# A change to a kernel

A Trainium2 kernel in raw Bass. Each change is traced through the code before it is run; then its result is given, and at the end why.

## The inputs

From the reference program:

~~~python
D_MODEL = 1024
BATCH = 1
SEQ = 256
DEPTH = 2
N_A_LAYERS = DEPTH // 2
N_B_LAYERS = DEPTH - N_A_LAYERS
D_FF = 2816
RWKV_HEAD = 64
RWKV_HEADS = D_MODEL // RWKV_HEAD
LORA_DECAY = 64
LORA_AAA = 64
LORA_GATE = 160
RWKV_LN_EPS = 64e-5
N_SHIFT_MIX = 6
DIFF_HEAD = 64
DIFF_HEADS = D_MODEL // (2 * DIFF_HEAD)
DIFF_V_HEAD = 2 * DIFF_HEAD
Q_BLOCK = 128
NORM_EPS = 1e-6
SUBLN_EPS = 1e-5
DEPTH_2 = 1
CHUNK = 64
HEAD_DIM = 64
RMS_EPS = 1e-6
NEG_INF = -1e30
SWA_Q_HEADS = 8
SWA_KV_HEADS = 2
SWA_GROUP = SWA_Q_HEADS // SWA_KV_HEADS
SWA_WINDOW = 128
SWA_WINDOW_CHUNKS = SWA_WINDOW // CHUNK
SWA_KEYS = (SWA_WINDOW_CHUNKS + 1) * CHUNK
SWA_WIDTH = SWA_Q_HEADS * HEAD_DIM
SWA_KV_WIDTH = SWA_KV_HEADS * HEAD_DIM
SB_HEADS = 8
SB_WIDTH = SB_HEADS * HEAD_DIM
SB_BLOCK = 128
N_BRANCHES = 2
IN_WIDTH = SWA_WIDTH + 2 * SWA_KV_WIDTH + 3 * SB_WIDTH + N_BRANCHES * D_MODEL
PEER_HEADS = 8
PEER_N_KEYS = 128
PEER_N_EXPERTS = PEER_N_KEYS * PEER_N_KEYS
PEER_QUERY_DIM = 256
def setup_inputs(seed=0):
    out = dict(first_inputs(seed))
    for name, value in second_inputs(seed + 1).items():
        if name != "x":
            out[name + "_2"] = value
    return out
def setup_inputs(seed=0):
    import zlib
    import numpy as np
    out = dict(_drawn_inputs(seed))
    spreads = {}
    factors = {'mix_norm': 2.719,
     'rwkv_w1': 4.083,
     'rwkv_w2': 4.118,
     'rwkv_a0': 2.799,
     'rwkv_k_k': 5.094,
     'rwkv_k_a': 4.238,
     'rwkv_ln_g': 4.64,
     'rwkv_ln_b': 3.757,
     'kv_norm': 3.61,
     'k_norm': 4.727,
     'diff_q_norm': 4.956,
     'diff_subln': 5.141,
     'mix_norm_gain_2': 3.862,
     'gate_bias_2': 2.985,
     'swa_q_gain_2': 8.0,
     'swa_k_gain_2': 8.0,
     'swa_sinks_2': 6.143,
     'ffn_norm_gain_2': 15.98}
    for name, (base, spread) in spreads.items():
        noise = np.random.default_rng([zlib.crc32(name.encode()), seed]).standard_normal(out[name].shape)
        drawn = base * np.exp(spread * noise) if base else spread * noise
        out[name] = jnp.asarray(drawn.astype(out[name].dtype))
    for name, factor in factors.items():
        out[name] = (out[name] * factor).astype(out[name].dtype)
    return out
~~~

## The kernel

This version passes the check below. Parts that the changes do not touch are left out, as marked.

~~~python
import math
from contextlib import ExitStack
import numpy as np
import concourse.bass as bass
import concourse.mybir as mybir
from concourse.alu_op_type import AluOpType as ALU
F32 = mybir.dt.float32
F32R = mybir.dt.float32r
U32 = mybir.dt.uint32
BF16 = mybir.dt.bfloat16
ACT = mybir.ActivationFunctionType
AX = mybir.AxisListType
P = 128
T = 256
TB = T // P
D = 1024
KC = D // P
# ... lines 18 to 21 left out
RAW_SLOTS = 4
LINE = 16
SLOTS = 3
BANK = 512
# ... lines 26 to 40 left out
FFN_TILES = 3 * FC
# ... lines 42 to 46 left out
    out, at = {}, 0
# ... lines 48 to 51 left out
FIRST, N_TILES = offsets(STAGES)
# ... lines 53 to 88 left out
def fm(buffer):
    return buffer.rearrange("p (c t) -> p c t", t=T)
# ... lines 91 to 115 left out
def load_tile(k, n):
    sync, slot = k.sync, n % RAW_SLOTS
    if n >= RAW_SLOTS:
        last = n - RAW_SLOTS
        sync.wait_ge(*(k.tile_used.at(last) if unsplit(last) else low_made(k, last)))
# ... lines 121 to 164 left out
def bank(k, name, emptied, key):
    b = k.bank_order[k.bank_turn % len(k.bank_order)]
    k.bank_turn += 1
    if k.bank_emptied[b]:
        before, at = k.bank_emptied[b]
        k.tensor.wait_ge(*before.at(at))
    k.bank_emptied[b] = (emptied, key)
    k.bank_of[name] = b
    return k.psum[:, b, :]
def banks_in_turn(k):
    at = k.bank_turn % len(k.bank_order)
    return k.bank_order[at:] + k.bank_order[:at]
def keep_running(k, ps, n):
# ... lines 178 to 183 stand in the diff
    return k.psum[:, k.bank_of.get(name, 0), :]
def products(k, out, still, moving, first, last):
    k.tensor.matmul(out, still[0], moving[0], start=first, stop=False)
    k.tensor.matmul(out, still[0], moving[1], start=False, stop=False)
    return k.tensor.matmul(out, still[1], moving[0], start=False, stop=last)
def part(pair, *index):
    return (pair[0][index], pair[1][index])
EVERY = slice(None)
def block(tb):
# ... lines 193 to 205 stand in the diff
    return n
def tensor_features(k, stage, src, ready=None, fill=0):
    first, end = FIRST[stage]
    for g in range((end - first) // 2):
        ps = bank(k, (stage, g), k.features_out, (stage, g))
        keep_running(k, ps, 0 if g else fill)
        feature_major(k, ps[:, 0:T], src, ready)
        feature_major(k, ps[:, T:2 * T], src)
        ready = None
def tensor_tokens(k, stage, src, out, ready=None, chunks=KC, first=0, width=BANK, after={}):
    at, end = FIRST[stage]
    rows = TILE // width
    for g in range((end - at) * rows // chunks):
        ps = [bank(k, (stage, tb, g), out, (stage, tb, g)) for tb in range(TB)]
        for c0 in range(0, chunks, rows):
            n, pair = take(k)
            pair = tuple(t.rearrange("p (k n) -> p k n", k=rows) for t in pair)
            for tb in range(TB):
# ... lines 224 to 228 left out
                if tb == 0 and c0 + rows == chunks:
                    ins.then_inc(*k.bank_summed.mark((stage, tb, g)))
            ins.then_inc(*k.tile_used.mark(n))
        ready = None
        if g in after:
            after[g]()
def turn(k, ps, src, n=4):
    for c in range(n):
        ins = k.tensor.transpose(ps[:, c * P:(c + 1) * P], src[:, c * P:(c + 1) * P], k.ident)
# ... lines 238 to 241 left out
    after = NORMS[s]
    return k.x_loaded[tb].at("x") if after is None else k.x_updated.at((after, tb, half))
def scalar_norm(k, s, xn, whole, ahead, parts=True):
# ... lines 245 to 261 left out
def vector_norm(k, s, xn, whole, gain, ahead, parts=True):
# ... lines 263 to 311 left out
def root(k, tb):
# ... lines 313 to 323 left out
        ps = bank(k, ("x", s, c), k.h_low_made, (s, c))
# ... lines 325 to 359 left out
def pool_x(k, s):
    split_low_on_pool(k, FIRST[FIRST_STAGE.get(s, s)][0] + 2)
    for tb in range(TB):
        k.pool.wait_ge(*k.mean_made.at((s, tb)))
        k.pool.tensor_tensor(root(k, tb), root(k, tb), k.minus_half[:, 0:1], ALU.pow).then_inc(*k.root_made.mark((s, tb)))
def vector_diagonal(k, s, diagonal):
    for tb in range(TB):
        k.vector.wait_ge(*root_known(k, s, tb))
        k.vector.tensor_scalar(half_root(k, tb), root(k, tb), 0.5, None, ALU.mult)
        k.vector.tensor_scalar(diagonal[:, block(tb)], k.ident, root(k, tb), None, ALU.mult).then_inc(
            *k.root_spread.mark((s, "diagonal")))
def tensor_spread_root(k, s, ones, diagonal):
    ps = bank(k, (s, "root"), k.low_sum_out, (s, "root"))
    k.tensor.wait_ge(*k.root_spread.at((s, "diagonal")))
    k.tensor.matmul(ps[:, 0:T], ones, diagonal, start=True, stop=True).then_inc(*k.x_turned.mark((s, "root")))
def scalar_spread_root(k, s, dst):
    k.scalar.wait_ge(*k.x_turned.at((s, "root")))
    k.scalar.activation(dst, result(k, (s, "root"))[:, 0:T], ACT.Copy).then_inc(*k.low_sum_out.mark((s, "root")))
# ... lines 378 to 381 left out
def h_by_token(k, s):
    def ready(tb, c):
# ... lines 384 to 386 left out
def vector_add(k, stage, tile):
    vector = k.vector
    for g in range(2):
        split_low(k, tile(g) + SLOTS)
        for tb in range(TB):
            vector.wait_ge(*(k.tile_used.at(tile(g)) if tb else k.bank_summed.at((stage, tb, g))))
            xs = k.x[:, tb, half_of(g)]
            vector.tensor_tensor(xs, result(k, (stage, tb, g)), xs, ALU.add).then_inc(
                *k.x_updated.mark((stage, tb, g), (NAMED_AFTER[stage], tb, g)))
NAMED_AFTER = {"w_o": "rwkv", "diff_w_o": "diff", "w_out": "mix2"}
def tensor_ffn(k, s):
    tensor, r = k.tensor, k.room[s]
# ... lines 399 to 404 stand in the diff
            if k.bank_emptied[b]:
                before, key = k.bank_emptied[b]
                tensor.wait_ge(*before.at(key))
        tensor.wait_ge(*k.hidden_low_made.at((s, f)))
        for tb, half in ((0, 0), (1, 0), (0, 1), (1, 1)):
            still = part((r["hidden_high"], r["hidden_low"]), EVERY, f % 3, block(tb))
            ins = products(k, k.psum[:, 2 * tb + half, :], still, part(pair, EVERY, half_of(half)), f == 0, f == FC - 1)
            if f == FC - 1 and (tb, half) != (1, 1):
# ... lines 413 to 420 stand in the diff
            down(f - 1)
    for f in range(FC - 3, FC):
        down(f)
    for tb in range(TB):
# ... lines 425 to 427 left out
def scalar_ffn(k, s):
    scalar, r, base = k.scalar, k.room[s], FIRST[s][0]
    scalar_x(k, s, base + SLOTS)
    for f in range(FC):
        up = base + ffn_tile(f, "up")
# ... lines 433 to 437 left out
        scalar.wait_ge(*k.gate_summed.at((s, f)))
        scalar.activation(r["act"][:, f % 3, 1, :], r["act"][:, f % 3, 1, :], ACT.Silu).then_inc(*k.silu_made.mark((s, f)))
        split_high(k, up + SLOTS + 1)
        scalar.wait_ge(*k.hidden_made.at((s, f)))
# ... lines 442 to 446 left out
def vector_ffn(k, s):
# ... lines 448 to 451 left out
    for f in range(FC):
        up, n = base + ffn_tile(f, "up"), f % 3
        gate, up_sum = result(k, (s, f, "gate")), result(k, (s, f, "up"))
        split_low(k, up + SLOTS - 1)
        vector.wait_ge(*k.low_sum_out.at((s, "root")))
        vector.wait_ge(*k.tile_used.at(up - 1))
        vector.tensor_tensor(r["act"][:, n, 1, :], gate[:, 0:T], r["root"][:, :], ALU.mult).then_inc(
            *k.gate_summed.mark((s, f)))
        split_low(k, up + SLOTS)
        vector.wait_ge(*k.tile_used.at(up))
# ... lines 462 to 468 left out
    last = base + FFN_TILES - 1
    split_low(k, last + SLOTS - 1)
    for tb, half in ((0, 0), (1, 0), (0, 1), (1, 1)):
        vector.wait_ge(*(k.tile_used.at(last) if (tb, half) == (1, 1) else k.bank_summed.at((s, tb, half))))
# ... lines 473 to 519 left out
def sync_rwkv(k, when):
    sync, r, A = k.sync, k.room["rwkv"], k.A
    if when == "first":
        a, b = CONST_AT["headspread"]
        sync.wait_ge(*k.tile_used.at(FIRST["ffn00"][1] - 1))
        for name, dst, src in (
# ... lines 526 to 530 left out
            sync.dma_start(dst, src).then_inc(*k.loaded[name].mark(name, by=16))
# ... lines 532 to 539 left out
MIXED = {1: 0, 3: 1, 4: 0, 5: 2, 0: 1, 2: 0}
def tensor_rwkv(k):
    tensor, r = k.tensor, k.room["rwkv"]
    use_banks(k, range(8))
    tensor_norm(k, "rwkv", r["xn"])
# ... lines 545 to 549 left out
        ps = bank(k, name, k.lora_hidden, name)
        tensor.wait_ge(*k.mixed.at((n, 1)))
        for c in range(KC):
            ins = tensor.matmul(ps[0:width, 0:T], weights(c), r["whole"][MIXED[n]][:, c, :], start=(c == 0),
                                stop=(c == KC - 1))
        ins.then_inc(*k.lora_done.mark(name))
    tensor.wait_ge(*k.loaded["w_in"].at("w_in"))
    pair = (("lora_w", 3, slice(0, 64)), ("lora_a", 4, slice(64, P)))
    ps = [bank(k, name, k.lora_hidden, name) for name, _, _ in pair]
# ... lines 559 to 569 left out
        ps = [bank(k, (name, c), k.lora_out, (name, c)) for name, _, _ in pair]
# ... lines 571 to 575 left out
    ps = bank(k, "norms", k.key_norm, "largest")
# ... lines 577 to 579 left out
        ins = tensor.matmul(ps[0:HEADS, 0:T], r["sel"][:, c, :], r["square"][:, c * T:(c + 1) * T], start=(c == 0),
                            stop=(c == KC - 1))
# ... lines 582 to 596 left out
        ps = bank(k, ("spread", c), k.key_normed, c)
# ... lines 598 to 602 left out
        ps = bank(k, ("w_r", g), k.scaled, ("r", g))
# ... lines 604 to 612 left out
    for g in range(2):
        if g:
            tensor_bonus(k)
        ps = [bank(k, ("w_v", tb, g), k.v_out, ("w_v", tb, g)) for tb in range(TB)]
        for c0 in range(0, KC, 2):
# ... lines 618 to 621 left out
            for tb in range(TB):
                for c in range(2):
                    still, last = values[:, c0 + c, block(tb)], c0 + c == KC - 1
                    if c0 + c == 0:
                        tensor.matmul(ps[tb], still, tile[:, c, :], start=True, stop=False, skip_group_check=True)
                    else:
                        for cols in (slice(0, T), slice(T, 2 * T)):
                            ins = tensor.matmul(ps[tb][:, cols], still, tile[:, c, cols], start=False, stop=last,
# ... lines 630 to 635 stand in the diff
    ps = bank(k, "bonus", k.scaled, "bonus")
    tensor.wait_ge(*k.rk_made.at("rk"))
    tensor.wait_ge(*k.key_norm.at("bonus_sel"))
    for tb in range(TB):
# ... lines 640 to 644 left out
    tensor, r = k.tensor, k.room["rwkv"]
    for name, src in (("b", r["b_s"]), ("k", r["k_s"])):
# ... lines 647 to 651 left out
def tensor_w_o(k):
    tensor, first = k.tensor, FIRST["w_o"][0]
    early = {}
# ... lines 655 to 661 left out
    for g in range(2):
        ps = [bank(k, ("w_o", tb, g), k.x_updated, ("w_o", tb, g)) for tb in range(TB)]
        for c0 in range(0, KC, 2):
            if (g, c0) not in early:
                n, pair = take(k)
                early[g, c0] = n, tuple(t.rearrange("p (k n) -> p k n", k=2) for t in pair)
                last = pass_tile(ps[0], early[g, c0][1], 0, c0)
# ... lines 669 to 675 left out
            if c0 + 2 == KC:
                last.then_inc(*k.bank_summed.mark(("w_o", 0, g)))
# ... lines 678 to 681 left out
    ps = bank(k, ("turned y", tb, half), k.y_low_made, (tb, half))
# ... lines 683 to 686 left out
    tensor, r = k.tensor, k.room["rwkv"]
    for gg in range(2):
        ps = [bank(k, (kind, tb, 2 * gg + h), taken_out, (kind, tb, 2 * gg + h)) for h in range(2)]
# ... lines 690 to 695 left out
def tensor_inverses(k):
    tensor, r = k.tensor, k.room["rwkv"]
# ... lines 698 to 701 left out
    for tb in range(TB):
        ps = [bank(k, ("X5", tb, beta), out[tb], ("X5", tb, beta)) for beta in range(2)]
        for m in range(HEADS):
            q, cols = tb * HEADS + m, slice(m * SMALL, (m + 1) * SMALL)
            for beta in range(2):
                low, up = rows_of(2 * beta), rows_of(2 * beta + 1)
# ... lines 708 to 711 left out
    for tb in range(TB):
        ps = [bank(k, ("TIT5", tb, beta), out[tb], ("TIT5", tb, beta)) for beta in range(2)]
        inverse = bank(k, ("TI5", tb), out[tb], ("TI5", tb))
        tensor.wait_ge(*out[tb].at(("X5", tb, 1)))
        for m in range(HEADS):
            q, cols = tb * HEADS + m, slice(m * SMALL, (m + 1) * SMALL)
            for beta in range(2):
                low, up = rows_of(2 * beta), rows_of(2 * beta + 1)
                tensor.matmul(ps[beta][low, cols], X5[up, q, :], turned[up, :, q], start=True, stop=True)
            up = rows_of(1)
# ... lines 722 to 724 left out
    low, up = rows_of(0, 2), rows_of(2, 2)
# ... lines 726 to 734 left out
        ps = bank(k, ("X6", 0, half), out[0], ("X6", 0, half))
# ... lines 736 to 741 left out
        ps = bank(k, ("X6", 1, half), out[1], ("X6", 1, half)), bank(k, ("TIT6", 0, half), out[0], ("TIT6", 0, half))
# ... lines 743 to 750 left out
        ps = bank(k, ("TIT6", 1, half), out[1], ("TIT6", 1, half))
# ... lines 752 to 758 left out
def take_out_inverses(k, tb, copy):
# ... lines 760 to 764 left out
    for beta in range(2):
        up = rows_of(2 * beta + 1)
        copy(("X5", tb, beta), X5[up, all16, :], small(("X5", tb, beta), up))
    yield
    for beta in range(2):
        low, up = rows_of(2 * beta), rows_of(2 * beta + 1)
# ... lines 771 to 773 left out
    low, up = rows_of(0, 2), rows_of(2, 2)
# ... lines 775 to 783 left out
def tensor_scan(k):
    tensor, r = k.tensor, k.room["rwkv"]
# ... lines 786 to 789 left out
    def add(ps, half, term, first=False, last=False):
# ... lines 791 to 797 left out
    def w(tb, half):
        tensor.wait_ge(*k.masked.at(("MAK", tb, 2 * half + 1)))
        tensor.wait_ge(*k.v_out.at(("w_v", tb, half)))
        ps = per_head("w", tb, half)
# ... lines 802 to 805 left out
        add(ps, half, lambda n: (r["MAK"][tb][:, place(n), :], head_of(values[tb], n)), first=not tb, last=True).then_inc(
            *k.per_head_done.mark(("w", tb, half)))
    def u(tb, half):
        tensor.wait_ge(*k.per_head_out.at(("w", tb, half)))
        tensor.wait_ge(*inverse_out(k)[tb].at(("TIT6", tb, 1)))
        add(per_head("u", tb, half), half, lambda n: (r["TIT"][:, tb * HEADS + place(n), :], head_of(r["wbuf"], n)),
            first=True, last=True).then_inc(*k.per_head_done.mark(("u", tb, half)))
    def y_known(tb, half):
        tensor.wait_ge(*k.masked.at(("MRK", tb, 2 * half + 1)))
        ps = per_head("y", tb, half)
# ... lines 816 to 819 left out
    def y(tb, half, ps):
        tensor.wait_ge(*k.masked.at(("MRB", tb, 2 * half + 1)))
        tensor.wait_ge(*k.per_head_out.at(("u", tb, half)))
        add(ps, half, lambda n: (r["MRB"][tb][:, place(n), :], head_of(r["ubuf"], n)), last=True).then_inc(
            *k.per_head_done.mark(("y", tb, half)))
    def state():
        ps = bank(k, "state", k.state_made, "S0")
# ... lines 827 to 865 left out
def vector_rwkv(k):
# ... lines 867 to 874 left out
    def mix(n, half):
        whole, mu = r["whole"][MIXED[n]], col(k, "mu", n)
# ... lines 877 to 884 left out
        vector.tensor_tensor(to[1][:, chunks, :], r["whole"][MIXED[n]][:, chunks, :], to[0][:, chunks, :].bitcast(F32),
                             ALU.subtract).then_inc(*k.mix_low_made.mark((n, half)))
# ... lines 887 to 911 left out
        ins = vector.tensor_tensor_scan(r["sums"][:, cols], r["keep"], r["sig"][:, cols], 0.0, ALU.mult, ALU.add)
# ... lines 913 to 923 left out
    vector.wait_ge(*k.key_root.at("root"))
# ... lines 925 to 943 left out
    vector.scalar_tensor_tensor(out=a_s[:, :, 0], in0=a_s[:, :, 0], scalar=-1.0, in1=r["first"], op0=ALU.mult, op1=ALU.mult)
# ... lines 945 to 949 left out
        cols, ps = half_of(g), result(k, ("w_r", g))
# ... lines 951 to 961 left out
    vector.wait_ge(*k.mt_made.at("diagonal"))
    vector.wait_ge(*k.lora_done.at("lora_g2"))
    vector.transpose(r["blocks"], r["diagonal"].rearrange("p q t -> p t q")).then_inc(*k.small_turned.mark("blocks"))
    steps = vector_substitution(k)
    def substitute(n):
        for _ in range(n):
            next(steps)
# ... lines 969 to 974 stand in the diff
    vector, r, done = k.vector, k.room["rwkv"], k.inverse_made
    blocks, inverse = r["blocks"], r["inverse"]
    vector.wait_ge(*k.small_turned.at("blocks"))
    vector.wait_ge(*k.constant_made.at("unit"))
# ... lines 979 to 1021 left out
    S0, ps = r["S0"], result(k, "state")
# ... lines 1023 to 1121 left out
def scalar_rwkv(k):
# ... lines 1123 to 1128 left out
    def mix_high(n, half):
# ... lines 1130 to 1132 left out
        scalar.activation(to[0][:, chunks, :], r["whole"][MIXED[n]][:, chunks, :], ACT.Copy).then_inc(
# ... lines 1134 to 1137 left out
        ps = result(k, ("w_k", g))
# ... lines 1139 to 1168 left out
    scalar.activation(r["inverse_norm"], r["inverse_norm"], ACT.Sqrt).then_inc(*k.key_root.mark("root"))
# ... lines 1170 to 1174 left out
        ins = scalar.activation(r["rate"][:, c * T:(c + 1) * T], r["aT"][:, c, :], ACT.Identity,
                                scale=col(k, "k_a")[:, c:c + 1], bias=r["one_less_k_a"][:, c:c + 1])
# ... lines 1177 to 1202 left out
        ins = scalar.activation(r["diagonal"][rows, :, :], r["MT"][rows, :, rows], ACT.Copy)
    ins.then_inc(*k.mt_made.mark("diagonal"))
    for g in range(2):
# ... lines 1206 to 1209 left out
        if g == 0:
            scalar.wait_ge(*k.small_turned.at("TI"))
            for quarter in range(2):
                rows = rows_of(quarter)
# ... lines 1214 to 1219 stand in the diff
def scalar_head_squares(k, tb, half):
    scalar, r = k.scalar, k.room["rwkv"]
    if tb:
        scalar.wait_ge(*k.per_head_done.at(("y", tb, half)))
# ... lines 1224 to 1269 left out
def pool_rwkv(k):
# ... lines 1271 to 1281 left out
    pool.memset(inverse[:, 0:SMALL * SMALL:SMALL + 1], 1.0).then_inc(*k.constant_made.mark("unit"))
# ... lines 1283 to 1325 left out
def vector_scale_heads(k, buffer, ss, root, key, done, width=HD):
    k.vector.wait_ge(*root.at(key))
# ... lines 1328 to 1332 left out
    r.update(whole=fm(scratch[:, 0, :]), xn=tm(scratch[:, 1, :]), k_tok=tm(scratch[:, 2, :]), square=scratch[:, 0, 0:BANK],
             kT=fm(shared[:, 0, :]), v_tok=tm(shared[:, 1, :]))
# ... lines 1335 to 1339 left out
    tensor_x(k, "kv")
# ... lines 1341 to 1346 left out
def scalar_kv(k):
    scalar, r, first = k.scalar, k.room["kv"], FIRST["w_kv"][0]
    scalar_x(k, "kv", first + SLOTS)
    for g in range(4):
        last = first + 4 * g + 3
        split_high(k, last + SLOTS)
        scalar.wait_ge(*k.tile_used.at(last))
        for tb in range(TB):
            dst = (r["k_tok"] if g < 2 else r["v_tok"])[:, tb, half_of(g % 2)]
            scalar.wait_ge(*root_known(k, "kv", tb))
            scalar.activation(dst, result(k, ("w_kv", tb, g)), ACT.Copy, scale=root(k, tb)).then_inc(
                *k.kv_out.mark(("w_kv", tb, g)))
def vector_kv(k):
    vector, r, first = k.vector, k.room["kv"], FIRST["w_kv"][0]
# ... lines 1361 to 1396 left out
    r.update(whole=fm(u(0)), xn=tm(u(1)), q_tok=tm(u(1)), o_tok=tm(u(1)), square=u(2)[:, 0:BANK], qT=fm(u(4)),
             turned=lambda n: u(9)[:, (n % 4) * BANK:(n % 4) * BANK + BANK], work=lambda n: u(5 + n % 4), lam=u(3)[:, 0:4 * HD],
             pairs=u(3)[:, BANK:BANK + 2 * HD], sums=k.small[:, 16:18], neg_lam=k.small[:, 18:19],
             subln=k.small[:, 19:20], stat=lambda n: k.small[:, 128 + 8 * (n % 4):136 + 8 * (n % 4)])
# ... lines 1401 to 1410 left out
def sync_diff(k):
    sync, r, A = k.sync, k.room["diff"], k.A
    sync.wait_ge(*k.tile_used.at(FIRST["ffn10"][1] - 1))
# ... lines 1414 to 1418 left out
def tensor_diff(k):
    tensor, r = k.tensor, k.room["diff"]
    shared = k.room["kv"]
    tensor_x(k, "diff")
    first_q = FIRST["diff_w_q"][0]
    def query_tile(i, ps):
        g, c0 = i // 4, 2 * (i % 4)
        n, pair = take(k)
        pair = tuple(t.rearrange("p (k n) -> p k n", k=2) for t in pair)
        for tb in range(TB):
            for c in range(c0, c0 + 2):
                if tb == 0 and g == 0:
                    tensor.wait_ge(*k.h_low_made.at(("diff", c)))
# ... lines 1432 to 1446 left out
        ps = [bank(k, ("scores", n, m), k.softened, n) for m in range(2)]
# ... lines 1448 to 1462 left out
        ps = bank(k, ("turned", n), k.turned_out, n)
# ... lines 1464 to 1467 left out
        ps = bank(k, ("values", n), k.attended, n)
# ... lines 1469 to 1480 left out
        n, pair = take(k)
        pair = tuple(t.rearrange("p (k n) -> p k n", k=2) for t in pair)
# ... lines 1483 to 1491 left out
    ps = query_banks(0)
    for i in range(4):
        query_tile(i, ps)
    ps = query_banks(1)
# ... lines 1496 to 1529 left out
def scalar_diff(k):
    scalar, r, first = k.scalar, k.room["diff"], FIRST["diff_w_q"][0]
    scalar_x(k, "diff", first + SLOTS)
    def copy_queries(g):
        for tb in range(TB):
# ... lines 1535 to 1538 left out
            scalar.wait_ge(*root_known(k, "diff", tb))
            scalar.activation(r["piece"](tb, g), result(k, ("diff_w_q", tb, g)), ACT.Copy, scale=root(k, tb)).then_inc(
# ... lines 1541 to 1588 left out
    for last in (5, 7):
        split_high(k, out + last + SLOTS)
def vector_diff(k):
    vector, r, first = k.vector, k.room["diff"], FIRST["diff_w_q"][0]
# ... lines 1593 to 1596 left out
        ins = vector.tensor_scalar(r["slopes"][:, h, :], k.ident, 2.0 ** (-8.0 * (h + 1) / DH), None, ALU.mult)
# ... lines 1598 to 1703 left out
def mix2_rooms(k):
# ... lines 1705 to 1707 left out
    r.update(window=m[:, 0:3 * P], before=m[:, 3 * P:6 * P], before_neg=m[:, 6 * P:9 * P], bias=u(0), sinks=k.small[:, 16:24],
             ones=u(9)[:, 0:P], diagonal=u(9)[:, P:P + T], root=u(9)[:, P + T:P + 2 * T], q_a=tm(u(1))[:, :, 0:BANK],
# ... lines 1710 to 1735 left out
def sync_mix2(k):
    sync, r, A = k.sync, k.room["mix2"], k.A
    sync.wait_ge(*k.tile_used.at(FIRST["ffn11"][1] - 1))
# ... lines 1739 to 1744 left out
def tensor_mix2(k):
    tensor, r = k.tensor, k.room["mix2"]
    tensor_x(k, "mix2")
    tensor_tokens(k, "in_q_a", k.hT, k.tokens_copied, x_by_token(k, "mix2"))
    tensor_tokens(k, "in_kv_a", k.hT, k.tokens_copied, width=T)
    tensor_spread_root(k, "mix2", r["ones"], r["diagonal"])
    first = FIRST["in_qk_b"][0]
    for g in range(4):
        ps = bank(k, ("in_qk_b", g), k.features_out if g < 2 else k.ka_made, ("in_qk_b", g))
# ... lines 1754 to 1766 left out
        before, key = k.bank_emptied[b]
# ... lines 1768 to 1778 left out
        ps = [bank(k, ("scores2", n, h), k.scores_out, (2, n, h)) for h in range(2)]
# ... lines 1780 to 1787 left out
        ps = bank(k, ("turned2", n), k.turned_out if stick else k.window_turned_out, (2, n))
# ... lines 1789 to 1803 left out
    def gate(i):
# ... lines 1805 to 1816 left out
    def turn_y(name, last):
        for tb in range(TB):
            ps = bank(k, (name, tb), k.y2_low_made, (name, tb))
            tensor.wait_ge(*k.attended.at((2, last)))
            turn(k, ps, r[name][:, tb, :]).then_inc(*k.y2_turned.mark((name, tb)))
    def ready(name):
        return lambda tb, c: c or tensor.wait_ge(*k.y2_low_made.at((name, tb)))
    for step in range(units + 4):
# ... lines 1825 to 1837 left out
        if step in GATE_STEPS:
            gate(GATE_STEPS.index(step))
    for b in range(2):
        k.bank_emptied[b] = (k.gates_biased, (b, 3))
    turned_to = k.bank_turn % len(k.bank_order)
    use_banks(k, k.bank_order[turned_to:] + k.bank_order[:turned_to] + [0, 1])
# ... lines 1844 to 1849 stand in the diff
            tensor.wait_ge(*k.merged_made.at(("whole", tb, half)))
            turn(k, ps, r["merged"][:, tb, half_of(half)]).then_inc(*k.merged_turned.mark((tb, half)))
    def merged_ready(tb, c):
        if c % 4 == 0:
            tensor.wait_ge(*k.merged_low_made.at((tb, c // 4)))
    tensor_tokens(k, "w_out", k.hT, k.x_updated, merged_ready)
def scalar_mix2(k):
    scalar, r = k.scalar, k.room["mix2"]
    first = FIRST["in_q_a"][0]
    scalar_x(k, "mix2", first + SLOTS)
    def copied(stage, dst, width=BANK):
        last = FIRST[stage][1] - 1
        split_high(k, last + SLOTS)
        scalar.wait_ge(*k.tile_used.at(last))
        for tb in range(TB):
            scalar.wait_ge(*root_known(k, "mix2", tb))
            scalar.activation(dst[:, tb, :], result(k, (stage, tb, 0))[:, 0:width], ACT.Copy, scale=root(k, tb)).then_inc(
# ... lines 1867 to 1871 left out
    for g in range(2):
        split_high(k, first + 2 * g + 1 + SLOTS)
        scalar.wait_ge(*k.tile_used.at(first + 2 * g + 1))
        src = result(k, ("in_qk_b", g)).rearrange("p (c t) -> p c t", t=T)
        scalar.activation(r["qbT"][:, 2 * g:2 * g + 2, :], src, ACT.Copy, scale=HD ** -0.5).then_inc(
# ... lines 1877 to 1927 left out
    gates, up = FIRST["in_gates"][0], FIRST["up_sb"][0]
# ... lines 1929 to 1950 left out
    split_high(k, up + SLOTS + 1)
    y_high("ya")
    for tb in range(TB):
        sigmoid(3, tb)
    for g in range(2):
        split_high(k, up + SLOTS + 2 + g)
# ... lines 1957 to 1962 stand in the diff
                        k.merged_high_made)
    for g in range(2):
        split_high(k, FIRST["w_out"][0] + 4 * g + 3 + SLOTS)
def vector_mix2(k):
    vector, r = k.vector, k.room["mix2"]
    first = FIRST["in_q_a"][0]
    vector_x(k, "mix2", first + SLOTS)
    vector.memset(r["ones"], 1.0)
# ... lines 1971 to 1991 left out
    for g in range(4):
# ... lines 1993 to 1997 left out
        else:
# ... lines 1999 to 2004 left out
            vector.wait_ge(*k.low_sum_out.at(("mix2", "root")))
            vector.tensor_tensor(r["kbT"][:, 2 * tb:2 * tb + 2, :], result(k, ("in_qk_b", g)).rearrange(
                "p (c t) -> p c t", t=T), across(r["root"], 2), ALU.mult).then_inc(*k.ka_made.mark(("in_qk_b", g)))
# ... lines 2008 to 2077 left out
    gates, up = FIRST["in_gates"][0], FIRST["up_sb"][0]
# ... lines 2079 to 2102 left out
    for name, i in (("up_sb", 0), ("up_swa", 1)):
        for g in range(2):
            last = FIRST[name][0] + 2 * g + 1
            split_low(k, last + SLOTS)
            for tb in range(TB):
                to, gate = r["merged"][:, tb, half_of(g)], r["gates"][tb][:, half_of(2 - 2 * i + g)]
                vector.wait_ge(*k.tile_used.at(last))
                vector.wait_ge(*k.gates_made.at((tb, 2 - 2 * i + g)))
                if i:
                    vector.tensor_tensor(r["part"][2 * g + tb], result(k, (name, tb, g)), gate, ALU.mult).then_inc(
                        *k.merged_made.mark((name, tb, g)))
                    vector.wait_ge(*k.merged_made.now())
                    vector.tensor_tensor(to, to, r["part"][2 * g + tb], ALU.add).then_inc(*k.merged_made.mark(("whole", tb, g)))
                else:
# ... lines 2117 to 2122 stand in the diff
                       k.merged_low_made, (tb, half))
    vector_add(k, "w_out", lambda g: FIRST["w_out"][0] + 4 * g + 3)
def pool_mix2(k):
    r = k.room["mix2"]
    first = FIRST["in_q_a"][0]
    pool_x(k, "mix2")
# ... lines 2129 to 2136 left out
PARTS = 3
LOTS = T // LOT
PICKS_UNTIL = 8 * 7
def peer_rooms(k):
    r = k.room["peer"]
    active, picked, onehot = r["active"], r["picked"], r["onehot"]
    unit = lambda n: active[:, 8 * n:8 * n + 8, :].rearrange("p j t -> p (j t)")
    r.update(unit=unit, whole=fm(unit(2)), ones=unit(3)[:, 0:P], diagonal=unit(3)[:, P:P + T], root=unit(3)[:, P + T:P + 2 * T],
             keys=unit(7).rearrange("p (s k) -> p s k", k=KEYS),
             qT=active[:, 8 * 8:8 * 10, :], score=[unit(12 + tb).rearrange("p (s k) -> p s k", k=KEYS) for tb in range(TB)],
             numbers=r["numbers"][:, :].rearrange("p (k t) -> p k t", t=LOT),
             pair_numbers=k.unread[:, 0:2 * KEYS].rearrange("p (k t) -> p k t", t=2),
             few_numbers=k.unread[:, 2 * KEYS:2 * KEYS + TOP])
    r["pick"] = [peer_pick(unit(14 + tb), unit(10 + tb)) for tb in range(TB)]
    r["i_of"] = lambda q: picked[:, 0, lot_of(q)]
# ... lines 2152 to 2179 left out
def sync_peer(k):
    sync, r, A = k.sync, k.room["peer"], k.A
    sync.wait_ge(*k.tile_used.at(FIRST["w_out"][1] - 1))
    sync.dma_start(r["iota"], A["consts"][:, P:2 * P]).then_inc(*k.loaded["iota"].mark("iota", by=16))
    sync.dma_start(r["unit"](7), A["sub_keys"]).then_inc(*k.loaded["sub_keys"].mark("sub_keys", by=16))
# ... lines 2185 to 2194 left out
def tensor_peer(k):
# ... lines 2196 to 2198 left out
    def normed(c):
        if c % 4 == 0:
            tensor.wait_ge(*k.h_low_made.at(("peer", "normed", c // 4)))
# ... lines 2202 to 2212 left out
    def turn_picks(tb):
        ps = bank(k, ("picks", tb), k.picked_made, tb)
        w = r["pick"][tb]
        tensor.wait_ge(*k.picks_made.at(("gate", tb)))
# ... lines 2217 to 2259 left out
    for pair in range(PAIRS):
        for i in range(2):
# ... lines 2262 to 2264 left out
            for tb in range(TB):
                still = part(k.hT, EVERY, 2 * (pair % 3) + i, block(tb))
                for half in range(2):
                    ins = products(k, result(k, ("values", tb, half)), still, part(w, EVERY, half_of(half)),
                                   pair == 0 and i == 0, pair == PAIRS - 1 and i == 1)
                    if pair == PAIRS - 1 and i == 1 and (tb, half) != (1, 1):
                        ins.then_inc(*k.bank_summed.mark(("peer", tb, half)))
            ins.then_inc(*k.tile_used.mark(n))
def scalar_peer(k):
# ... lines 2274 to 2276 left out
    def normed_high(half):
        chunks = slice(4 * half, 4 * half + 4)
        scalar.wait_ge(*k.gain_applied.at(("peer", half)))
        scalar.activation(k.hT[0][:, chunks, :], r["whole"][:, chunks, :], ACT.Copy).then_inc(
            *k.h_high_made.mark(("peer", "normed", half)))
    def scores(h):
        scalar.wait_ge(*k.expert_scores_done.at(h))
        for tb in range(TB):
            scalar.wait_ge(*root_known(k, "peer", tb))
# ... lines 2286 to 2288 left out
    def gate(tb):
        w = r["pick"][tb]
        scalar.wait_ge(*k.picks_made.at(("shifted", tb)))
        scalar.activation(w["gate"], w["gate"], ACT.Exp).then_inc(*k.gate_exp.mark(tb))
# ... lines 2293 to 2303 left out
    def out(g):
# ... lines 2305 to 2308 left out
        else:
# ... lines 2310 to 2312 left out
            if g == 0:
                scalar.wait_ge(*k.h_low_made.at(("peer", "normed", 1)))
# ... lines 2315 to 2350 left out
def vector_peer(k):
# ... lines 2352 to 2357 left out
    def joined(half):
        vector.wait_ge(*k.h_low_made.at(("peer", KC - 1)))
# ... lines 2360 to 2362 left out
    def normed(half):
        vector.wait_ge(*k.low_sum_out.at(("peer", "root")))
        vector.wait_ge(*k.gain_applied.at(("peer", "joined", half)))
        vector.tensor_tensor(four_chunks(half, r["whole"]), four_chunks(half, r["whole"]), across(r["root"], 4),
                             ALU.mult).then_inc(*k.gain_applied.mark(("peer", half)))
    def normed_low(half):
        vector.wait_ge(*k.h_high_made.at(("peer", "normed", half)))
# ... lines 2370 to 2396 left out
    def pick(tb, step):
# ... lines 2398 to 2413 left out
        elif step < 16:
# ... lines 2415 to 2420 left out
            if part_of == 0:
                vector.wait_ge(*done.now())
                if half == 0:
                    vector.tensor_scalar(w["raw"], w["position"], by, None, op).then_inc(*done.mark())
                    vector.wait_ge(*done.now())
                    vector.tensor_copy(w["part"][side], w["raw"]).then_inc(*done.mark())
# ... lines 2427 to 2438 left out
        elif step == 17:
            vector.wait_ge(*k.gate_exp.at(tb))
            vector.tensor_reduce(w["total"], w["gate"], AX.X, ALU.add).then_inc(*done.mark())
# ... lines 2442 to 2444 left out
            vector.tensor_tensor(w["gate"], w["gate"], spread(w["total"], TOP), ALU.mult).then_inc(
                *done.mark(("gate", tb)))
        elif step == 19:
            vector.wait_ge(*k.picks_turned.at(tb))
            gate, numbers = result(k, ("picks", tb))[:, 0:P], result(k, ("picks", tb))[:, P:3 * P]
            part_of = [r["picked"][:, 2 + n, block(tb)] for n in range(PARTS)]
            rest = spare[:, 0:P]
            vector.tensor_copy(part_of[0], gate).then_inc(*k.picked_made.mark())
            vector.wait_ge(*k.picked_made.now())
            vector.tensor_tensor(rest, gate, part_of[0], ALU.subtract).then_inc(*k.picked_made.mark())
# ... lines 2455 to 2537 left out
    for tb in range(TB):
        for half in range(2):
            xs = k.x[:, tb, half_of(half)]
            vector.wait_ge(*(k.tile_used.at(N_TILES - 1) if (tb, half) == (1, 1) else k.bank_summed.at(("peer", tb, half))))
            vector.tensor_tensor(xs, result(k, ("values", tb, half)), xs, ALU.add).then_inc(
                *k.x_updated.mark(("peer", tb, half)))
def pool_peer(k):
    pool_x(k, "peer")
# ... lines 2546 to 2584 stand in the diff
    k.pool.wait_ge(*k.loaded["ident"].at("ident"))
    pool_x(k, "ffn00")
    pool_rwkv(k)
    pool_x(k, "ffn01")
    pool_kv(k)
    split_low_on_pool(k, FIRST["ffn10"][0] + 2)
# ... lines 2591 to 2594 left out
def sync_program(k, out):
# ... lines 2596 to 2600 left out
    w_k, w_r, w_o = (FIRST[name][0] for name in ("w_k", "w_r", "w_o"))
# ... lines 2602 to 2609 left out
    for tb in range(TB):
        sync.wait_ge(*k.x_updated.at(("peer", tb, 1)))
# ... lines 2612 to 2615 left out
def rooms(k, nc):
    def room(s, keep=None, **sizes):
        stack = keep or ExitStack()
        for name, (shape, dtype) in sizes.items():
            k.room.setdefault(s, {})[name] = stack.enter_context(nc.sbuf_tensor(f"{s}_{name}", shape, dtype))
        return stack
    ffn = dict(ones=([P, P], F32), diagonal=([P, T], F32), root=([P, T], F32), act=([P, 3, 2, T], F32), hidden_high=([P, 3, T], F32R), hidden_low=([P, 3, T], F32R))
# ... lines 2623 to 2628 stand in the diff
    room("rwkv", late=([P, 2, UNIT], F32)).close()
    whole.close()
    room("ffn01", **ffn).close()
    shared = room("kv", shared=([P, 2, UNIT], F32))
    room("kv", scratch=([P, 3, UNIT], F32)).close()
    room("ffn10", **ffn).close()
    room("diff", arena=([P, 10, UNIT], F32), dist=([P, T], F32), distance=([P, T], BF16), slopes=([P, DH, P], BF16)).close()
    shared.close()
    room("ffn11", **ffn).close()
    room("mix2", under_yb=([P, 3, UNIT], F32), yb_split=([P, 2, 4, T], F32R), under_ya=([P, 3, UNIT], F32),
         ya_split=([P, 2, 4, T], F32R)).close()
# ... lines 2640 to 2645 stand in the diff
    room("peer", active=([P, KEYS, T], F32), onehot=([P, 2, 1 + PARTS, LOT * KEYS], BF16), j_hot=([P, LOT * KEYS], BF16)).close()
    whole.close()
    rwkv_rooms(k), kv_rooms(k), diff_rooms(k), mix2_rooms(k), peer_rooms(k)
def program(nc, A, out, stack, tables):
# ... lines 2650 to 2652 left out
    sb = lambda name, shape, dtype=F32: stack.enter_context(nc.sbuf_tensor(name, shape, dtype))
    def signal(name):
        return Signal(stack.enter_context(nc.semaphore(name)), tables.setdefault(name, {}))
    k.x = sb("x", [P, TB, D])
# ... lines 2657 to 2665 stand in the diff
    k.cols = sb("cols", [P, -(-N_COLS // LINE) * LINE])[:, 0:N_COLS]
    k.ident = sb("ident", [P, P])[:, :]
    k.small = sb("small", [P, 256])
    k.unread = sb("unread", [P, BANK], BF16)
    k.minus_half = sb("minus_half", [P, 16])[:, :]
    k.psum = stack.enter_context(nc.psum_tensor("psum", [P, 8, BANK], F32))
# ... lines 2672 to 2904 left out
~~~

## The check

Each version is built for the chip and then run in the instruction-level simulator with its race detector on. The run must end, and the outputs must be finite and agree with the reference within bounds. A version can fail by a data race, a semaphore race, a deadlock, NaN or inf, wrong values, a read of memory that it has not written, or a refusal by the build. The simulator fills memory that was never written with NaN and refuses most reads of bytes that still belong to an earlier tile. The race detector takes semaphore waits and drains, with what follows from them, as order. Queue order serves between TensorE's matmuls and transposes, except in the row-tile case below; on another engine it does not order a compute instruction's write after an earlier compute instruction's read, whatever the distance. It also counts as data races, when nothing orders them, two engines on one PSUM bank and 32-partition quadrant, reads included; two matmuls from different row tiles of one tiling mode into one bank and quadrant; and two Pool instructions in which different Q7 cores both read or both write the same 16 partitions, the cores being counted from each operand's start partition. A wait on an engine's compute instruction covers its earlier compute instructions. Most reads of SBUF or PSUM bytes last written under another tensor's name are refused, padding included.

## Change 1, to the kernel above

~~~diff
--- before.py
+++ after.py
@@ -178,6 +178,12 @@
     still = k.ident.bitcast(BF16)
     for _ in range(n):
         k.tensor.matmul(ps[:, 0:2 * P], still[:, 0:P], still, start=True, stop=True)
+H_FROM = {"ffn00": 4, "rwkv": 0, "w_o": 16, "ffn01": 8, "kv": 16, "ffn10": 12, "diff": 16, "ffn11": 0, "mix2": 0,
+          "w_out": 16, "peer": 0}
+def place_h(k, stage):
+    at = H_FROM[stage]
+    both = k.h_whole[:, at:at + 2 * KC * T].rearrange("p (c w t) -> p c w t", w=2, t=T)
+    k.hT = (both[:, :, 0, :], both[:, :, 1, :])
 def use_banks(k, banks):
     k.bank_order, k.bank_turn = list(banks), 0
 def result(k, name):
@@ -193,13 +199,17 @@
     return slice(tb * P, (tb + 1) * P)
 def half_of(n):
     return slice(n * BANK, (n + 1) * BANK)
-def feature_major(k, ps, src, ready=None, passed=None):
+def products_low_between(k, out, still, moving, first, last):
+    k.tensor.matmul(out, still[0], moving[0], start=first, stop=False)
+    k.tensor.matmul(out, still[1], moving[0], start=False, stop=False)
+    return k.tensor.matmul(out, still[0], moving[1], start=False, stop=last)
+def feature_major(k, ps, src, ready=None, passed=None, three=products):
     n, pair = take(k)
     pair = tuple(t.rearrange("p (k n) -> p k n", k=KC) for t in pair)
     for c in range(KC):
         if ready:
             ready(c)
-        ins = products(k, ps, part(pair, EVERY, c, EVERY), part(src, EVERY, c, EVERY), c == 0, c == KC - 1)
+        ins = three(k, ps, part(pair, EVERY, c, EVERY), part(src, EVERY, c, EVERY), c == 0, c == KC - 1)
         if passed:
             passed(c, ins)
     ins.then_inc(*k.tile_used.mark(n))
@@ -399,6 +409,7 @@
     tensor_x(k, s)
     use_banks(k, range(4, 8))
     ready = x_by_feature(k, s)
+    three = products_low_between if s == "ffn11" else products
     def down(f):
         n, pair = take(k)
         for b in range(4 if f == 0 else 0):
@@ -413,8 +424,9 @@
                 ins.then_inc(*k.bank_summed.mark((s, tb, half)))
         ins.then_inc(*k.tile_used.mark(n))
     for f in range(FC):
-        feature_major(k, bank(k, (s, f, "gate"), k.gate_summed, (s, f))[:, 0:T], k.hT, ready if f == 0 else None)
-        feature_major(k, bank(k, (s, f, "up"), k.hidden_made, (s, f))[:, 0:T], k.hT)
+        feature_major(k, bank(k, (s, f, "gate"), k.gate_summed, (s, f))[:, 0:T], k.hT, ready if f == 0 else None,
+                      three=three)
+        feature_major(k, bank(k, (s, f, "up"), k.hidden_made, (s, f))[:, 0:T], k.hT, three=three)
         if f == 0:
             tensor_spread_root(k, s, r["ones"][:, :], r["diagonal"][:, :])
         if 0 < f < FC - 2:
@@ -630,6 +642,7 @@
                                                 skip_group_check=True)
             ins.then_inc(*k.tile_used.mark(n))
     tensor_scan(k)
+    place_h(k, "w_o")
     tensor_w_o(k)
 def tensor_bonus(k):
     tensor, r = k.tensor, k.room["rwkv"]
@@ -969,6 +982,7 @@
     substitute(4)
     scale_r(3)
     substitute(4)
+    place_h(k, "w_o")
     vector_scan(k, substitute)
     vector_add(k, "w_o", lambda g: FIRST["w_o"][0] + 4 * g + 3)
 def vector_substitution(k):
@@ -1214,6 +1228,7 @@
                 ins = scalar.activation(r["TI"][rows, :, rows], r["straight"][rows, :, :].rearrange("p j q -> p q j"),
                                         ACT.Copy)
             ins.then_inc(*k.small_placed.mark("TI"))
+    place_h(k, "w_o")
     scalar_scan(k)
     for g in range(2):
         split_high(k, FIRST["w_o"][0] + 4 * g + 3 + SLOTS)
@@ -1844,6 +1859,7 @@
     tensor_tokens(k, "up_sb", r["y2"]["yb"], k.merged_made, ready("yb"), chunks=4,
                   after={0: lambda: turn_y("ya", last_window)})
     tensor_tokens(k, "up_swa", r["y2"]["ya"], k.merged_made, ready("ya"), chunks=4)
+    place_h(k, "w_out")
     for half in range(2):
         for tb in range(TB):
             ps = bank(k, ("merged", tb, half), k.merged_low_made, (tb, half))
@@ -1957,6 +1973,7 @@
         for tb in range(TB):
             sigmoid(g, tb)
     split_high(k, FIRST["up_swa"][1] - 1 + SLOTS)
+    place_h(k, "w_out")
     for half in range(2):
         for tb in range(TB):
             turned_high(k.hT[0][:, 4 * half:4 * half + 4, block(tb)], ("merged", tb, half), k.merged_turned, (tb, half),
@@ -2117,6 +2134,7 @@
                     vector.tensor_tensor(to, result(k, (name, tb, g)), gate, ALU.mult).then_inc(
                         *k.merged_made.mark((name, tb, g)))
     split_low(k, FIRST["w_out"][0] + SLOTS - 1)
+    place_h(k, "w_out")
     for half in range(2):
         for tb in range(TB):
             turned_low(part(k.hT, EVERY, slice(4 * half, 4 * half + 4), block(tb)), ("merged", tb, half), k.merged_high_made,
@@ -2546,39 +2564,66 @@
     split_low_on_pool(k, N_TILES)
 def tensor_program(k):
     k.tensor.wait_ge(*k.loaded["ident"].at("ident"))
+    place_h(k, "ffn00")
     tensor_ffn(k, "ffn00")
+    place_h(k, "rwkv")
     tensor_rwkv(k)
+    place_h(k, "ffn01")
     tensor_ffn(k, "ffn01")
+    place_h(k, "kv")
     tensor_kv(k)
+    place_h(k, "ffn10")
     tensor_ffn(k, "ffn10")
+    place_h(k, "diff")
     tensor_diff(k)
+    place_h(k, "ffn11")
     tensor_ffn(k, "ffn11")
+    place_h(k, "mix2")
     tensor_mix2(k)
+    place_h(k, "peer")
     tensor_peer(k)
 def scalar_program(k):
     k.scalar.wait_ge(*k.loaded["cols"].at("cols"))
+    place_h(k, "ffn00")
     scalar_ffn(k, "ffn00")
+    place_h(k, "rwkv")
     scalar_rwkv(k)
+    place_h(k, "ffn01")
     scalar_ffn(k, "ffn01")
+    place_h(k, "kv")
     scalar_kv(k)
+    place_h(k, "ffn10")
     scalar_ffn(k, "ffn10")
+    place_h(k, "diff")
     scalar_diff(k)
+    place_h(k, "ffn11")
     scalar_ffn(k, "ffn11")
+    place_h(k, "mix2")
     scalar_mix2(k)
+    place_h(k, "peer")
     scalar_peer(k)
 def vector_program(k):
     k.vector.memset(k.minus_half, -0.5).then_inc(*k.constant_made.mark("minus_half"))
     k.vector.wait_ge(*k.loaded["cols"].at("cols"))
     for tb in range(TB):
         k.vector.wait_ge(*k.x_loaded[tb].at("x"))
+    place_h(k, "ffn00")
     vector_ffn(k, "ffn00")
+    place_h(k, "rwkv")
     vector_rwkv(k)
+    place_h(k, "ffn01")
     vector_ffn(k, "ffn01")
+    place_h(k, "kv")
     vector_kv(k)
+    place_h(k, "ffn10")
     vector_ffn(k, "ffn10")
+    place_h(k, "diff")
     vector_diff(k)
+    place_h(k, "ffn11")
     vector_ffn(k, "ffn11")
+    place_h(k, "mix2")
     vector_mix2(k)
+    place_h(k, "peer")
     vector_peer(k)
 def pool_program(k):
     k.pool.wait_ge(*k.constant_made.at("minus_half"))
@@ -2623,6 +2668,7 @@
     room("ffn00", **ffn).close()
     whole = room("rwkv", arena=([P, 15, UNIT], F32), masks=([P, 3 * P], F32), scratch=([P, 256], F32))
     early = ExitStack()
+    early.enter_context(nc.sbuf_tensor("rwkv_line", [P, LINE], F32))
     k.room["rwkv"]["mixed"] = tuple(early.enter_context(nc.sbuf_tensor(f"rwkv_mixed_{n}", [P, KC, T], F32R))
                                     for n in ("high", "low"))
     early.close()
@@ -2640,6 +2686,7 @@
     room("mix2", arena=([P, 15, UNIT], F32), masks=([P, 9 * P], F32)).close()
     whole = room("peer", picked=([P, 2 + PARTS, T], BF16), numbers=([P, KEYS * LOT], BF16))
     early = ExitStack()
+    early.enter_context(nc.sbuf_tensor("peer_line", [P, LINE], F32))
     k.room["peer"]["first"] = tuple(early.enter_context(nc.sbuf_tensor(f"peer_first_{n}", [P, KC, T], F32R))
                                     for n in ("high", "low"))
     early.close()
@@ -2657,9 +2704,7 @@
     k.room = {"rwkv": {}}
     with nc.sbuf_tensor("rwkv_spare", [P, 2, UNIT], F32) as spare:
         k.room["rwkv"]["spare"] = spare
-    k.h_both = sb("hT", [P, KC, 2, T], F32R)
-    k.hT = (k.h_both[:, :, 0, :], k.h_both[:, :, 1, :])
-    sb("line", [P, LINE])
+    k.h_whole = sb("hT", [P, 2 * KC * T + LINE], F32R)
     k.raw = sb("raw_tiles", [P, RAW_SLOTS, TILE])
     k.high = sb("tile_high", [P, SLOTS, TILE], F32R)
     k.low = sb("tile_low", [P, SLOTS, TILE], F32R)
~~~

### Trace

1. Hunks in the diff's order.
 - `H_FROM`/`place_h`: rebinds `k.hT` to a window of 2·8·256 = 4096 floats inside `k.h_whole`, starting at float 0, 4, 8, 12 or 16 by stage.
 - `products_low_between`, `feature_major(three=)`: swaps the second and third matmul of a product.
 - `tensor_ffn`: uses that order for "ffn11".
 - rwkv (tensor, vector, scalar): `place_h(k, "w_o")` before the w_o work.
 - mix2 (tensor, scalar, vector): `place_h(k, "w_out")`.
 - The three programs: one `place_h` before each stage; `pool_program` and `sync_program` get none.
 - `rooms`: `rwkv_line` before `rwkv_mixed_*`, `peer_line` before `peer_first_*`, both [P, 16] F32.
 - `program`: `h_both` and `line` become one tensor [P, 4112] F32R named "hT".

2. `products_low_between`. The order becomes high·high (start=first), low·high (start=False), high·low (start=False, stop=last). With `c == 0` the first matmul still clears the bank's bits; the Trainium skill's page on PSUM says that later matmuls without the flag add where the bit is set. The same three terms are summed with only the rounding order changed. The returned instruction is still the last of the three, so `ins.then_inc(*k.tile_used.mark(n))` still covers both weight halves. TensorE completes matmuls in program order. Nothing is found here.

3. Window bounds and legality. The largest offset is 16: 16 + 4096 = 4112, exactly `2 * KC * T + LINE`. Offsets 4, 8 and 12 are whole floats, so 4-byte alignment holds. "p (c w t) -> p c w t" with w=2, t=256 gives c=8, and `both[:, :, 0, :]` has the shape of the old `k.h_both[:, :, 0, :]`. The bytes total 16448 before (16384 + 64) and 16448 after, so later tensors in `program` need not move. Every view is in bounds.

4. Do the engines agree on the window? The tensor, scalar and vector programs each call `place_h` with the same names in the same stage order, and each inserts "w_o" or "w_out" between the same stages. In the vector program `place_h(k, "w_out")` follows the up_sb/up_swa loop and precedes `turned_low(part(k.hT, ...))`; scalar places before `turned_high(k.hT[0]...)`; tensor places after `up_swa`. They agree. Whether Pool touches `k.hT` in unprinted lines cannot be told; the printed `pool_x` touches only `root`.

5. Is a shifted window written while the old one is read? For "w_out", the new bytes of chunk c lie 16 floats above the old ones. Scalar writes through `turned_high(..., k.merged_turned, (tb, half))`, whose mark is put on a transpose by `turn(...).then_inc(*k.merged_turned.mark((tb, half)))`. That transpose stands after all earlier mix2 matmuls on TensorE, and a wait on it covers TensorE's earlier compute instructions. For the x stages the transposes of the next stage likewise follow the previous stage's matmuls on the queue. No overlap from the shift is visible in the printed lines.

6. Old name under the new window? `rwkv_spare` occupied the place of hT before hT was allocated, so floats may last have been written as `rwkv_spare`. The window for "w_o" is 16..4111; y's high and low halves for all chunks are written there before use, judging by the marks `y_low_made`. ffn01 then writes its own 8..4103. Each stage reads only its own window, so leftovers at 0..15 stay unread.

7. Room "rwkv": `rwkv_line` takes 64 bytes, then mixed high and low 8192 each. After `early.close()`, `late=([P, 2, UNIT], F32)` begins at the same base. UNIT is unprinted, but `fm` on one unit needs 8·256 = 2048 floats. High now spans floats 16..2063 and low 2064..4111 of that place; `late[1]` (2048..4095) now meets the last 16 floats of high. Who writes `late` and when is left out, so this one stays undecided.

8. Room "peer", same arithmetic. `picked` and `numbers` stay open, `early` takes the next address and is closed, and `active=([P, KEYS, T], F32)` then starts at that address. Before the change: high at floats 0..2047, which is `unit(0)`; low at 2048..4095, `unit(1)`. `unit(n)` is rows 8n..8n+7 of T = 256 floats, 2048 each. After: line 0..15, high 16..2063, low 2064..4111. `unit(2)` starts at float 4096. Thus low's last 16 floats (index 2032..2047, chunk 7, tokens 240..255) are the first 16 floats of `unit(2)`.

9. What lies in `unit(2)`? `whole=fm(unit(2))`: its floats 0..15 are chunk 0, tokens 0..15. Are `whole` and `first` alive together? `joined(half)` in `vector_peer` opens with `vector.wait_ge(*k.h_low_made.at(("peer", KC - 1)))`: the last low chunk of the peer input has been made. Its body is not printed, but `normed` then waits on `("peer", "joined", half)` and multiplies `four_chunks(half, r["whole"])` in place, so `joined(half)` leaves high plus low in `whole`, four chunks at a time. `normed_high` writes the normed form into `k.hT`, which suggests that the unnormed split is the pair in `first`.

10. Run that by hand. `joined(0)` writes `whole` chunks 0..3, including floats 4096..4111, right over low chunk 7, tokens 240..255. `joined(1)` then reads low chunks 4..7, those bytes among them. The only wait shown is on `h_low_made`, which came before `joined(0)`'s write. The Trainium skill's page on VectorE says that a same-engine read after write is not safe without a semaphore, so nothing shown orders this pair. TensorE's query products also read low chunk 7 as their operand; the shown wait does not cover those reads, so vector's write into the 64 bytes may race them too.

11. Would a refusal come sooner? The read in `joined(1)` also meets bytes last written under the name `active`, which is refused. TensorE and VectorE are both released by the last low chunk, so the unordered pair comes no later. Before the change `unit(1)` ended at 4095 and nothing met.

12. Forecast. The swapped product, the moving window and the `place_h` calls close. The fault expected first is the 64-byte shift of `peer_first_low` into `whole`: a data race in the peer stage, with the stale-name read as the nearest alternative. The unprinted body of `joined` and the unprinted readers of `first` carry the remaining doubt.

Verdict before the run: it fails with a data race (chance of passing: 27 in 100).

### Result

The version failed with a data race.

~~~text
RaceCondition: Single-core race (core 0)
WRITE(peer_active) without proper synchronization with prior op READ(peer_first_low) which is PE instruction #8220, but this WRITE is only synchronized with PE instructions through #8173.
Prior Instruction I-10931 :  PE Matmult out=[dt.float32@psum_set+2304:[[4096, 128], [1, 256]]] in=[dt.float32r@peer_first_low_set+1792:[[2048, 128], [1, 256]], dt.float32r@tile_high_set+1920:[[3072, 128], [1, 128]]] start_tensor_calc=False stop_tensor_calc=False tile_size=(128, 128) tile_position=(0, 0) 
Current Instruction I-23767 : DVE TensorTensor wait:S[h_low_made]>=64 out=[dt.float32@peer_active_set+4096:[[32768, 128], [1, 1024]]] in=[dt.float32@peer_first_high_set:[[2048, 128], [1, 1024]], dt.float32@peer_first_low_set:[[2048, 128], [1, 1024]]] op=AluOpType.add  update:S[gain_applied]++1
~~~

## Trying a fix

Step 10's last sentence found it: PE #8220 reads `peer_first_low`+1792 (chunk 7); the DVE write at `peer_active`+4096, covered only through #8173, is `joined(0)`. Disjoint bytes are needed: keeping `peer_line`, `whole` moves up one `LINE`, and `ones`, `diagonal`, `root` move ahead of its end.

~~~diff
--- before.py
+++ after.py
@@ -2160,5 +2160,8 @@
     active, picked, onehot = r["active"], r["picked"], r["onehot"]
     unit = lambda n: active[:, 8 * n:8 * n + 8, :].rearrange("p j t -> p (j t)")
-    r.update(unit=unit, whole=fm(unit(2)), ones=unit(3)[:, 0:P], diagonal=unit(3)[:, P:P + T], root=unit(3)[:, P + T:P + 2 * T],
+    after_first = active[:, 16:32, :].rearrange("p j t -> p (j t)")[:, LINE:]
+    behind = after_first[:, KC * T:KC * T + P + 2 * T]
+    r.update(unit=unit, whole=fm(after_first[:, 0:KC * T]), ones=behind[:, 0:P], diagonal=behind[:, P:P + T],
+             root=behind[:, P + T:P + 2 * T],
              keys=unit(7).rearrange("p (s k) -> p s k", k=KEYS),
              qT=active[:, 8 * 8:8 * 10, :], score=[unit(12 + tb).rearrange("p (s k) -> p s k", k=KEYS) for tb in range(TB)],
~~~

`peer_first_low` ends at float 4111 and `whole` now takes 4112 to 6159; `ones`, `diagonal` and `root` follow through 6799, still inside `unit(3)`, which ends at 8191. Nothing is allocated anew, so the space total stands. The risk is a left-out line that places something else in the 16 newly used floats behind `root`, or a second race that the first one hid, such as in the shifted boundary between high and low. Both look unlikely. Chance of passing: 83 in 100.

The patched version passed the check.

The run confirms that the disjoint layout passes; it tests no hunk alone, and the patched version was not run on a chip. The patch cures the fault, adds no wait and gives up nothing of the change. Dropping `peer_line` would also part the bytes, but lose that shift. The cause's "ahead of its end" is wrong: `ones` starts at float 6160, just past `whole`. Naming `joined(0)` rested on its left-out body.

## Why change 1 failed

The deciding rule comes from the message: a write must be ordered after another engine's earlier read. The wait on `h_low_made` shows that low was made, not that TensorE has finished reading it. Before the change, separate bytes protected these lines, not a wait.

A chip would be exposed too. The Trainium skill's architecture page calls unsynchronised concurrent access a real hazard. Likely (not run), the half of the join that covers chunks 4..7 would also add overwritten low values.

The trace in hindsight. Step 8's arithmetic decided it, with steps 9 and 10 finding the writer and the reader. The message bears out the guess about `joined`, whose body is left out: one DVE instruction adds high and low, 1024 floats of each. It names the TensorE read that step 10 put second, not the Vector pair put first.

Step 4's remark that the printed `pool_x` touches only `root` is wrong, without effect here: `pool_x` also reads `k.minus_half` and calls `split_low_on_pool`, whose body is left out. Step 11's ordering of the faults rested on unprinted lines, though the race did come first. Its stale-name read and step 10's Vector pair cannot arise from this overlap in the patched version, since low ends at 4111 and `whole` starts at 4112. Step 7's doubt about `rwkv_line` is settled for the check: the patched version keeps it.

To carry over. When a pad shifts a buffer that shares freed space with another, recompute its whole range against every view in that space that is written while it is live. For each overlap, check that every read that still needs the old bytes is ordered before the write, by a wait or an explicit drain, or by what follows from them; a wait on the producer alone does not show that.
